# A change to a kernel

A Trainium2 kernel in Tile for eight cores. Each change is traced through the code before it is run; then its result is given, and at the end why.

## The inputs

From the reference program:

~~~python
D_MODEL = 1024
BATCH = 1
SEQ = 2048
DEPTH = 1
CONV_CH = D_MODEL // 4
CONV_GROUPS = 4
CONV_WIDTH = 31
RET_VDIM = 64
RET_KDIM = RET_VDIM // 2
RET_HEADS = (3 * D_MODEL // 8) // RET_VDIM
RET_CHUNK = 128
ATT_HDIM = 64
ATT_HEADS = (3 * D_MODEL // 8) // ATT_HDIM
DILATED_BRANCHES = ((128, 1), (512, 4), (2048, 16))
ATT_BLOCK = 128
N_BUCKETS = 32
MAX_DISTANCE = 2048
D_FF = 4 * D_MODEL
EPS = 1e-6
ROPE_BASE = 10000.0
NEG_INF = -1e30
RET_W = RET_HEADS * RET_VDIM
ATT_W = ATT_HEADS * ATT_HDIM
MIX_W = CONV_CH + RET_W + ATT_W
IN_SIZES = (2 * CONV_CH, RET_HEADS * RET_KDIM, RET_HEADS * RET_KDIM, RET_W, RET_W, ATT_W, ATT_W, ATT_W)
IN_W = sum(IN_SIZES)
IN_SPLITS = [sum(IN_SIZES[:i + 1]) for i in range(len(IN_SIZES) - 1)]
kernel_name = "hybrid_conv_retention_dilated_attn"
F32 = jnp.float32
_drawn_inputs = setup_float32
def setup_float32(seed: int = 0) -> dict:
    key = jax.random.key(0)
    ks = jax.random.split(key, 15)
    nrm = lambda k, shape: jax.random.normal(k, shape, F32)
    return {
        "x": nrm(ks[0], (BATCH, SEQ, D_MODEL)),
        "norm1_g": 1.0 + 0.02 * nrm(ks[1], (DEPTH, D_MODEL)),
        "w_in": nrm(ks[2], (DEPTH, D_MODEL, IN_W)) * D_MODEL ** -0.5,
        "conv_w": nrm(ks[3], (DEPTH, CONV_WIDTH, CONV_CH)) * CONV_WIDTH ** -0.5,
        "conv_b": 0.02 * nrm(ks[4], (DEPTH, CONV_CH)),
        "conv_g": 1.0 + 0.02 * nrm(ks[5], (DEPTH, CONV_CH)),
        "ret_g": 1.0 + 0.02 * nrm(ks[6], (DEPTH, RET_W)),
        "q_g": 1.0 + 0.02 * nrm(ks[7], (DEPTH, ATT_HDIM)),
        "k_g": 1.0 + 0.02 * nrm(ks[8], (DEPTH, ATT_HDIM)),
        "w_out": nrm(ks[9], (DEPTH, MIX_W, D_MODEL)) * MIX_W ** -0.5,
        "norm2_g": 1.0 + 0.02 * nrm(ks[10], (DEPTH, D_MODEL)),
        "w_ff1": nrm(ks[11], (DEPTH, D_MODEL, D_FF)) * D_MODEL ** -0.5,
        "w_ff2": nrm(ks[12], (DEPTH, D_FF, D_MODEL)) * D_FF ** -0.5,
        "rel_bias": 0.1 * nrm(ks[13], (N_BUCKETS, ATT_HEADS)),
    }
def setup_float32(seed=0):
    import zlib
    import numpy as np
    out = dict(_drawn_inputs(seed))
    spreads = {}
    factors = {'norm1_g': 3.174,
     'conv_b': 19.315,
     'conv_g': 60.84,
     'ret_g': 7.328,
     'q_g': 8.0,
     'k_g': 8.0,
     'norm2_g': 10.65,
     'rel_bias': 23.417}
    for name, (base, spread) in spreads.items():
        noise = np.random.default_rng([zlib.crc32(name.encode()), seed]).standard_normal(out[name].shape)
        drawn = base * np.exp(spread * noise) if base else spread * noise
        out[name] = __import__('jax').numpy.asarray(drawn.astype(out[name].dtype))
    for name, factor in factors.items():
        out[name] = (out[name] * factor).astype(out[name].dtype)
    return out
def setup_inputs():
    return {k: jnp.asarray(v).astype(jnp.bfloat16) for k, v in setup_float32(0).items()}
~~~

## The kernel

This version passes the check below.

~~~python
import math
import ml_dtypes
import numpy as np
import concourse.bass as bass
from concourse import mybir
BF = mybir.dt.bfloat16
F32 = mybir.dt.float32
AF = mybir.ActivationFunctionType
ALU = mybir.AluOpType
AX = mybir.AxisListType
SEQ, D = 2048, 1024
NEG = -1.0e30
EPS = 1e-6
GROUPS = [list(range(8))]
C_CONV, C_RQ, C_RK, C_RV, C_RG, C_AQ, C_AK, C_AV = 0, 512, 704, 896, 1280, 1664, 2048, 2432
TA, TB, TCP, TD, TE, TN = 0, 384, 896, 1088, 1280, 1536
def input_shard_spec():
    return {}
def _bucket(dist):
    dist = np.asarray(dist)
    nf = np.maximum(dist, 1).astype(np.float32)
    large = 16 + (np.log(nf / np.float32(16)) / np.float32(math.log(2048 / 16)) * np.float32(16)).astype(np.int32)
    large = np.minimum(large, 31)
    return np.where(dist < 16, dist, large)
def _tables():
    gam = 1.0 - 2.0 ** (-5.0 - np.arange(6, dtype=np.float64))
    sc = 32.0 ** -0.5
    p = np.arange(128)
    ncst = 1 + 128 + 12 + 16 + 2
    cst = np.zeros((8, 128, ncst), np.float32)
    inv = 1.0 / (10000.0 ** np.linspace(0.0, 1.0, 16))
    for c in range(8):
        cst[c, :, 0] = 1.0 if c > 0 else 0.0
        for t in range(2):
            ang = (256 * c + 128 * t + p)[:, None] * inv[None, :]
            cst[c, :, 1 + 32 * t:1 + 32 * t + 32] = np.repeat(np.cos(ang), 2, axis=1)
            s = np.repeat(np.sin(ang), 2, axis=1)
            s[:, 0::2] *= -1
            cst[c, :, 65 + 32 * t:65 + 32 * t + 32] = s
        cst[c, :, 129:135] = gam[None, :] ** (127 - p)[:, None] * sc
        cst[c, :, 135:141] = gam[None, :] ** (p + 1)[:, None]
        for s_ in range(2):
            h = np.minimum(p // 32 + 4 * s_, 5)
            for r in range(8):
                if r < c:
                    cst[c, :, 141 + 2 * r + s_] = gam[h] ** (256.0 * (c - 1 - r))
            cst[c, :, 157 + s_] = gam[h] ** 128
    i = np.arange(128)
    diff = i[None, :] - p[:, None]
    dec = np.where(diff[:, None, :] >= 0, gam[None, :, None] ** np.maximum(diff, 0)[:, None, :], 0.0) * sc
    dec = dec.astype(ml_dtypes.bfloat16).reshape(128, 768)
    oh = np.zeros((8, 33, TN), np.float32)
    def put(c, base, dist, dil, ok):
        ok = ok & (dist >= 0) & (dist <= 128)
        b = _bucket(np.clip(dist, 0, 128) * dil)
        for n in range(len(dist)):
            if ok[n]:
                oh[c, b[n], base + n] = 1.0
            else:
                oh[c, 32, base + n] = NEG
    for c in range(8):
        x = np.arange(384)
        put(c, TA, 383 - x, 1, np.full(384, c > 0))
        x = np.arange(512)
        put(c, TB, 255 - x, 1, np.full(512, True))
        x = np.arange(192)
        put(c, TCP, 128 + 64 * (c % 2) - (x - 63), 4, np.full(192, c > 1))
        put(c, TD, 64 * (c % 2) - (x - 63), 4, np.full(192, True))
        x = np.arange(256)
        put(c, TE, 16 * c - (x - 15), 16, np.full(256, True))
    oh = oh.astype(ml_dtypes.bfloat16)
    bo = (np.equal.outer(p // 64, p // 64) / 64.0).astype(ml_dtypes.bfloat16)
    ident = np.eye(128).astype(ml_dtypes.bfloat16)
    fold = np.tile(np.eye(32), (4, 1)).astype(ml_dtypes.bfloat16)
    mats = np.concatenate([bo, ident, fold], axis=1)
    return cst, dec, oh, mats
def kernel(tc, ins, outs):
    nc = tc.nc
    PE, V, A, G, SP = nc.tensor, nc.vector, nc.scalar, nc.gpsimd, nc.sync
    cst_np, dec_np, oh_np, mats_np = _tables()
    cst_d = nc.inline_tensor(cst_np, name="cst")
    dec_d = nc.inline_tensor(dec_np, name="dec")
    oh_d = nc.inline_tensor(oh_np, name="ohd")
    mats_d = nc.inline_tensor(mats_np, name="mats")
    NCST = cst_np.shape[2]
    x_d = ins["x"][0]
    w_in = ins["w_in"][0].rearrange("(k p) c -> p k c", p=128)
    w_out = ins["w_out"][0].rearrange("(k p) c -> p k c", p=128)
    w_ff1 = ins["w_ff1"][0].rearrange("(k p) c -> p k c", p=128)
    w_ff2 = ins["w_ff2"][0].rearrange("(k p) c -> p k c", p=128)
    out_v = outs[0][0].rearrange("(R n r) d -> r n R d", R=8, r=4)
    from contextlib import ExitStack
    es = ExitStack()
    with es:
        E3 = {mybir.EngineType.SP, mybir.EngineType.Pool, mybir.EngineType.PE}
        es.enter_context(tc.manual_schedule(engines=E3))
        pp = es.enter_context(tc.sbuf_pool(name="persist", bufs=1))
        ps = es.enter_context(tc.psum_pool(name="ps", bufs=1))
        dr = es.enter_context(tc.tile_pool(name="dr", bufs=1, space=bass.MemoryType.DRAM))
        def mm_ps(shape=None, dt=F32):
            return ps.tile(shape or [128, 512], dt, tag="mm", bufs=2, name="mm")
        def cv_ps():
            return ps.tile([128, 512], F32, tag="cv", bufs=1, name="cv")
        def s_ps():
            return ps.tile([128, 1024], F32, tag="S", bufs=2, name="S")
        def tp_ps(shape):
            return ps.tile(shape, BF, tag="tp", bufs=1, name="tp")
        pid = SP.partition_id()
        A.add_instruction(mybir.InstLoadActFuncSet(act_func_set_id=6, name=nc.get_next_instruction_name(), engine=mybir.EngineType.Activation))
        xsp = pp.tile([128, 2, D], BF, name="xsp")
        wo = pp.tile([128, 8, D], BF, name="wo")
        mixT = pp.tile([128, 8, 256], BF, name="mixT")
        mats = pp.tile([128, 288], BF, name="mats_t")
        bones, ident, fold = mats[:, 0:128], mats[:, 128:256], mats[:, 256:288]
        gall = pp.tile([128, 128], F32, name="gall")
        one = pp.tile([128, 1], F32, name="one")
        gal2 = pp.tile([128, 16], F32, name="gal2")
        epst = pp.tile([128, 1], F32, name="epst")
        st_ss = pp.tile([128, 8], F32, name="st_ss")
        st_ln = pp.tile([128, 8], F32, name="st_ln")
        st_r = pp.tile([128, 8], F32, name="st_r")
        junk = pp.tile([128, 64], BF, name="junk")
        ep = tc.tile_pool(name="early", bufs=1)
        ea = ep.__enter__()
        wp = tc.tile_pool(name="win", bufs=1, side="right")
        e = wp.__enter__()
        xs = e.tile([128, 2, D], BF, name="xs")
        xh = e.tile([32, D], BF, name="xh")
        cst = e.tile([128, NCST], F32, name="cst_t")
        oh = e.tile([33, TN], BF, tag="oh", name="oh_t")
        vecs = e.tile([128, 128], BF, name="vecs")
        vecs2 = e.tile([32, 128], BF, name="vecs2")
        relx = e.tile([33, 6], BF, name="relx")
        V.memset(vecs[:], 0.0)
        V.memset(relx[:], 1.0)
        V.memset(vecs2[:], 0.0)
        V.memset(epst[:], EPS)
        V.memset(one[:], 1.0)
        wk = e.tile([128, 8, 384], BF, tag="wA", name="wk")
        wv = e.tile([128, 8, 384], BF, tag="wB", name="wv")
        wr = e.tile([128, 8, 768], BF, name="wr")
        wq = e.tile([128, 8, 384], BF, tag="wq", bufs=1, name="wq")
        wcv = e.tile([128, 8, 512], BF, name="wcv")
        decT = e.tile([128, 6, 128], BF, name="decT")
        def rows(dst, r0, n, ap, eng=G):
            eng.dma_start(out=dst[r0:r0 + n, :], in_=ap.rearrange("o (r f) -> (o r) f", f=128))
        for t in range(2):
            SP.dma_start(out=xs[:, t, :], in_=x_d[bass.ds(pid * 256 + 128 * t, 128), :])
        SP.dma_start(out=xh[:], in_=x_d[bass.ds(((pid + 7) % 8) * 256 + 224, 32), :])
        SP.dma_start(out=cst[:], in_=cst_d[bass.ds(pid, 1), :, :].rearrange("o p c -> (o p) c"))
        SP.dma_start(out=wk[:], in_=w_in[:, :, C_AK:C_AK + 384])
        SP.dma_start(out=oh[:], in_=oh_d[bass.ds(pid, 1), :, :].rearrange("o p c -> (o p) c"))
        SP.dma_start(out=wv[:], in_=w_in[:, :, C_AV:C_AV + 384])
        SP.dma_start(out=wq[:], in_=w_in[:, :, C_AQ:C_AQ + 384])
        SP.dma_start(out=wcv[:], in_=w_in[:, :, C_CONV:C_CONV + 512])
        SP.dma_start(out=wr[:], in_=w_in[:, :, C_RQ:C_RQ + 768])
        G.dma_start(out=mats[:], in_=mats_d[:, :])
        rows(vecs, 0, 8, ins["norm1_g"], A)
        cw = ins["conv_w"][0]
        for tap in range(4):
            nr = 8 if tap < 3 else 7
            (A, G)[tap % 2].dma_start(out=vecs[32:32 + 8 * nr, 32 * tap:32 * tap + 32], in_=bass.AP(cw.tensor, cw.offset + 256 * tap, [[1024, nr], [32, 8], [1, 32]]))
        for r, n in ((8, "q_g"), (9, "k_g")):
            G.dma_start(out=vecs[r:r + 1, :].rearrange("o (two f) -> o two f", two=2), in_=ins[n][:, :].unsqueeze(1).to_broadcast([1, 2, 64]))
        G.dma_start(out=relx[0:32, :], in_=ins["rel_bias"][:, :])
        rows(vecs2, 0, 8, ins["norm2_g"])
        rows(vecs2, 8, 2, ins["conv_b"])
        rows(vecs2, 10, 2, ins["conv_g"])
        rows(vecs2, 12, 3, ins["ret_g"])
        T = ea.tile([128, 1280, 6], BF, name="T")
        bdA = e.tile([128, 2, 4, 64], BF, name="bdA")
        bdB = e.tile([64, 2, 2, 64], BF, name="bdB")
        G.memset(T[:, 640:896, :], NEG)
        G.memset(bdA[:], 0.0)
        G.memset(bdB[:], 0.0)
        def rstd(ss, ln, r):
            n = ss.shape[0]
            A.activation(ln, ss, AF.Ln, bias=epst[0:n, :])
            A.activation(r, ln, AF.Exp, scale=-0.5)
        def bc(ap, n):
            return ap.unsqueeze(2).to_broadcast([ap.shape[0], ap.shape[1], n])
        def sig(src, n, tag):
            ex = e.tile([128, 512], F32, tag="sig", bufs=3, name="sig")[:, 0:n]
            V.tensor_scalar(ex, src, -43.0, None, op0=ALU.max)
            A.activation(ex, ex, AF.Exp, scale=-1.0)
            A.activation(ex, ex, AF.Ln, bias=one[:])
            A.activation(ex, ex, AF.Exp, scale=-1.0)
            return ex
        V.memset(junk[:], 0.0)
        def keep(n, w=512):
            warm = cv_ps()
            for _ in range(n):
                PE.matmul(warm[:, 0:w], lhsT=junk[:, 0:1].to_broadcast([128, 128]), rhs=junk[:, 0:1].to_broadcast([128, w]), start=True, stop=True)
        keep(18)
        kvs = e.tile([128, 2, 128], F32, name="kvs")
        V.memset(kvs[:], 0.0)
        h, hh = xs, xh
        hT = e.tile([128, 8, 288], BF, name="hT")
        dump = mixT[:, 0:4, :].rearrange("p k t -> p (k t)")
        dump2 = mixT[:, 4:8, :].rearrange("p k t -> p (k t)")
        with tc.manual_schedule(engines={mybir.EngineType.DVE, mybir.EngineType.Activation}):
            vid = V.partition_id()
            A.activation(dump, xs[:, 0, :], AF.Square, scale=1.0 / 32, accum_out=st_ss[:, 0:1])
            rstd(st_ss[:, 0:1], st_ln[:, 0:1], st_r[:, 0:1])
            V.tensor_tensor_reduce(out=dump2, in0=xs[:, 1, :], in1=xs[:, 1, :], scale=1.0 / 1024, scalar=0.0, op0=ALU.mult, op1=ALU.add, accum_out=st_ss[:, 1:2])
            A.activation(dump[0:32, :], xh[:], AF.Square, scale=1.0 / 32, accum_out=st_ss[0:32, 2:3])
            V.tensor_scalar(h[:, 0, :], xs[:, 0, :], st_r[:, 0:1], None, op0=ALU.mult)
            rstd(st_ss[:, 1:2], st_ln[:, 1:2], st_r[:, 1:2])
            rstd(st_ss[0:32, 2:3], st_ln[0:32, 2:3], st_r[0:32, 2:3])
            V.tensor_scalar(h[:, 1, :], xs[:, 1, :], st_r[:, 1:2], None, op0=ALU.mult)
            V.tensor_scalar(hh[:], xh[:], st_r[0:32, 2:3], cst[0:32, 0:1], op0=ALU.mult, op1=ALU.mult)
        gtp = tp_ps([128, 128])
        PE.transpose(gtp[:], vecs[:], ident)
        V.tensor_copy(gall[:], gtp[:])
        kg8 = e.tile([128, 1], F32, name="kg8")
        V.tensor_scalar(kg8[:], gall[:, 8:9], 0.125, None, op0=ALU.mult)
        for k2 in range(4):
            tp = (tp_ps if k2 % 2 else lambda sh: mm_ps(sh, BF))([128, 2, 288])
            for k in range(2):
                kk = 2 * k2 + k
                for t in range(2):
                    PE.transpose(tp[:, k, 32 + 128 * t:160 + 128 * t], h[:, t, 128 * kk:128 * kk + 128], ident)
                PE.transpose(tp[:, k, 0:32], hh[:, 128 * kk:128 * kk + 128], ident[0:32, 0:32])
            keep(1)
            V.tensor_scalar(hT[:, 2 * k2, :], tp[:, 0, :], gall[:, 2 * k2:2 * k2 + 1], None, op0=ALU.mult)
            A.activation(hT[:, 2 * k2 + 1, :], tp[:, 1, :], AF.Copy, scale=gall[:, 2 * k2 + 1:2 * k2 + 2])
        hTh = [hT[:, k, 32:288] for k in range(8)]
        hTp = [hT[:, k, 32:288].rearrange("p (j a r) -> p r a j", j=16, a=4) for k in range(8)]
        bt = mm_ps()
        for n in range(12):
            PE.matmul(bt[:, 6 * n:6 * n + 6], lhsT=oh[:, 128 * n:128 * n + 128], rhs=relx[:], start=True, stop=True)
        bts = e.tile([128, 12, 6], BF, name="bts")
        V.tensor_copy(bts[:].rearrange("p n h -> p (n h)"), bt[:, 0:72])
        kvall = e.tile([128, 8, 128], BF, name="kvall")
        kall = ea.tile([128, 8, 768], BF, name="kall")
        vall = dr.tile([SEQ, 384], BF, name="vall")
        wp_ = e.tile([128, 64, 32], BF, name="wp_")
        G.tensor_tensor(wp_[:], bc(gall[:, 32:96], 32), fold.unsqueeze(1).to_broadcast([128, 64, 32]), op=ALU.mult)
        xw = e.tile([128, 8, 286], BF, name="xw")
        hcd = dr.tile([256, 292], BF, name="hcd")
        ccx = tc.collective(replica_groups=GROUPS, shared_outs=[kall[:], vall[:], kvall[:]], sems=3)
        cc = ccx.__enter__()
        def qk_proj(w):
            pq = s_ps()
            for b in range(3):
                for k in range(8):
                    PE.matmul(pq[:, 256 * b:256 * b + 256], lhsT=w[:, k, 128 * b:128 * b + 128], rhs=hTp[k], start=k == 0, stop=k == 7)
            sq = e.tile([128, 768], BF, tag="sq", bufs=1, name="sq")
            A.activation(sq[:, 0:512], pq[:, 0:512], AF.Square)
            A.activation(sq[:, 512:768], pq[:, 512:768], AF.Square)
            return pq, sq
        def qk_norm(st, dst, g, rev):
            pq, sq = st
            res = None
            for c0, n in ((0, 512), (512, 256)):
                pm = mm_ps()
                PE.matmul(pm[:, 0:n], lhsT=bones, rhs=sq[:, c0:c0 + n], start=True, stop=True)
                ln = e.tile([128, 512], F32, tag="sig", bufs=3, name="qln")
                A.activation(ln[:, 0:n], pm[:, 0:n], AF.Ln, bias=epst[:])
                A.activation(ln[:, 0:n], ln[:, 0:n], AF.Exp, scale=-0.5)
                m = n // 64
                o = dst[:].rearrange("p b (r x) -> p (b r) x", r=4)[:, c0 // 64:c0 // 64 + m]
                res = V.scalar_tensor_tensor(o[:, :, ::-1] if rev else o, in0=pq[:, c0:c0 + n].rearrange("p (m x) -> p m x", m=m), scalar=g, in1=ln[:, 0:n].rearrange("p (m x) -> p m x", m=m), op0=ALU.mult, op1=ALU.mult)
            return res
        hc = e.tile([128, 2, 292], BF, name="hc")
        V.memset(hc[:, :, 288:292], 0.0)
        def glu_mm(cb):
            pg = s_ps()
            for half in (1, 0):
                for k in range(8):
                    PE.matmul(pg[:, 512 * half:512 * half + 288], lhsT=wcv[:, k, 256 * half + 128 * cb:256 * half + 128 * cb + 128], rhs=hT[:, k, :], start=k == 0, stop=k == 7)
            ex = sig(pg[:, 512:800], 288, "c")
            return lambda: V.tensor_tensor(hc[:, cb, 0:288], pg[:, 0:288], ex, op=ALU.mult)
        conv_st, conv_q = {}, []
        def conv_gen():
            for cb in range(2):
                pc = cv_ps()
                for r in range(8):
                    for q in range(4):
                        g = 4 * cb + q
                        PE.matmul(pc[32 * q:32 * q + 32, 0:256], lhsT=wp_[:, 8 * r + g, :], rhs=xw[:, g, 2 + 4 * r:258 + 4 * r], start=r == 0, stop=r == 7, skip_group_check=True)
                    if r < 7:
                        yield
                cv = e.tile([128, 256], F32, tag="cvb", bufs=2, name="cvb")
                A.activation(cv[:], pc[:, 0:256], AF.Identity, bias=gal2[:, 8 + cb:9 + cb])
                sq = e.tile([128, 256], BF, tag="csq", bufs=2, name="csq")
                A.activation(sq[:], cv[:], AF.Square)
                conv_st[cb] = (cv, sq)
                yield
        conv_it = conv_gen()
        def conv(n):
            for _ in range(n):
                next(conv_it, None)
        def conv_norm(cb):
            cv, sq = conv_st[cb]
            pm = mm_ps()
            PE.matmul(pm[:, 0:256], lhsT=bones, rhs=sq[:], start=True, stop=True)
            ln = e.tile([128, 512], F32, tag="sig", bufs=3, name="qln")[:, 0:256]
            A.activation(ln, pm[:, 0:256], AF.Ln, bias=epst[:])
            A.activation(ln, ln, AF.Exp, scale=-0.5)
            def second():
                V.scalar_tensor_tensor(cv[:], in0=cv[:], scalar=gal2[:, 10 + cb:11 + cb], in1=ln, op0=ALU.mult, op1=ALU.mult)
                if cb:
                    return
                third()
            def third():
                ex = sig(cv[:], 256, "c2")
                last = lambda: (V if cb else G).tensor_tensor(mixT[:, cb, :].rearrange("p (r n) -> p n r", r=4), cv[:].rearrange("p (n r) -> p n r", r=4), ex.rearrange("p (n r) -> p n r", r=4), op=ALU.mult)
                if cb:
                    return last
                last()
            return (second, third) if cb else second
        def tm(w, c0, n, t, alloc=None):
            pq = (alloc or mm_ps)()
            for k in range(8):
                PE.matmul(pq[:, 0:n], lhsT=hTh[k][:, 128 * t:128 * t + 128], rhs=w[:, k, c0:c0 + n], start=k == 0, stop=k == 7)
            return pq
        kT = ea.tile([128, 3, 256], BF, name="kT")
        qT = ea.tile([128, 3, 256], BF, name="qT")
        vh = ea.tile([128, 2, 384], BF, name="vh")
        kst = qk_proj(wk)
        pv = tm(wv, 0, 384, 0)
        V.tensor_copy(vh[:, 0, :], pv[:, 0:384])
        qk_norm(kst, kT, gall[:, 9:10], False)
        pv = tm(wv, 0, 384, 1)
        V.tensor_copy(vh[:, 1, :], pv[:, 0:384])
        inc = cc.remote_dma_broadcast_einops(kall[:], kT[:].rearrange("p b t -> p (b t)"), remote_sem=cc.sems[0], repeat="R p f -> S p R f")
        cc.wait_inc(cc.sems[0], inc, acquire=[kall[:]])
        vdst = vall[:].rearrange("(R t p) f -> t R p f", R=8, t=2)
        inc = 0
        for t in range(2):
            inc += cc.remote_dma_broadcast_einops(vdst[t], vh[:, t, :], remote_sem=cc.sems[1], repeat="R p f -> S R p f")
        cc.wait_inc(cc.sems[1], inc, acquire=[vall[:]])
        tbl = dr.tile([TN, 6], BF, name="tbl")
        SP.dma_start(out=tbl[:].rearrange("(n p) h -> p n h", p=128), in_=bts[:])
        wrg = e.tile([128, 8, 384], BF, tag="wA", name="wrg")
        SP.dma_start(out=wrg[:], in_=w_in[:, :, C_RG:C_RG + 384])
        SP.dma_start(out=decT[:].rearrange("p h i -> p (h i)"), in_=dec_d[:, :])
        tt = tbl[:].tensor
        def skew(r0, n, col, width, off, dims):
            SP.dma_start(
                out=T[r0:r0 + n, col:col + width, :].rearrange("p w h -> p (w h)"),
                in_=bass.AP(tt, off * 6, dims + [[1, 6 * width]]))
        def skews(i):
            if i < 2:
                for rl in range(2):
                    skew(64 * rl, 64, 896 * i, 128, TA + 3 - 2 * i - rl, [[24, 4], [96, 16]])
                    skew(64 * rl, 64, 896 * i + 128, 256, TB + 3 - 2 * i - rl, [[24, 4], [96, 16]])
            else:
                for rl in range(2):
                    skew(64 * rl, 64, 384, 128, TCP, [[6, 4], [24, 16]])
                    skew(64 * rl, 64, 512, 128, TD, [[6, 4], [24, 16]])
                    for a in range(4):
                        skew(64 * rl + 16 * a, 16, 640 + 128 * (1 - a % 2), 128, TE, [[6, 16]])
        skews(0)
        skews(2)
        rot = e.tile([128, 2, 2, 192], BF, name="rot")
        qd = e.tile([128, 2, 192], BF, name="qd")
        kd = e.tile([128, 2, 192], BF, name="kd")
        rv = e.tile([128, 2, 384], BF, name="rv")
        sg = e.tile([128, 2, 384], F32, name="sg")
        def rotary(t, pq, mid1=lambda: None, mid2=lambda: None):
            src = pq[:, 0:384].rearrange("p (h i) -> p h i", h=12)
            s4 = pq[:, 0:384].rearrange("p (h i two) -> p h i two", h=12, two=2)
            C = cst[:, 1 + 32 * t:33 + 32 * t].unsqueeze(1).to_broadcast([128, 12, 32])
            S = cst[:, 65 + 32 * t:97 + 32 * t].rearrange("p (i two) -> p i two", two=2)
            a = e.tile([128, 12, 32], F32, tag="rota", bufs=1, name="rota")
            b = e.tile([128, 12, 16, 2], F32, tag="rotb", bufs=1, name="rotb")
            V.tensor_tensor(a[:], src, C, op=ALU.mult)
            mid1()
            for two in range(2):
                V.tensor_tensor(b[:, :, :, two], s4[:, :, :, 1 - two], S[:, :, two].unsqueeze(1).to_broadcast([128, 12, 16]), op=ALU.mult)
            mid2()
            V.tensor_tensor(rot[:, t].rearrange("p w f -> p (w f)"), a[:].rearrange("p h i -> p (h i)"), b[:].rearrange("p h i two -> p (h i two)"), op=ALU.add)
            V.tensor_tensor(kd[:, t, :].rearrange("p (h i) -> p h i", h=6), rot[:, t, 1, :].rearrange("p (h i) -> p h i", h=6), bc(cst[:, 129:135], 32), op=ALU.mult)
        def qdec(t):
            G.tensor_tensor(qd[:, t, :].rearrange("p (h i) -> p h i", h=6), rot[:, t, 0, :].rearrange("p (h i) -> p h i", h=6), bc(cst[:, 135:141], 32), op=ALU.mult)
        def gate_mm(t):
            pg = tm(wrg, 0, 384, t, (lambda: ps.tile([128, 512], F32, tag="tp", bufs=1, name="tp")) if t else cv_ps)
            ex = sig(pg[:, 0:384], 384, "g")
            return lambda: V.tensor_tensor(sg[:, t, :], pg[:, 0:384], ex, op=ALU.mult)
        es.enter_context(tc.manual_schedule(engines={mybir.EngineType.DVE, mybir.EngineType.Activation}))
        qst = qk_proj(wq)
        hc0 = glu_mm(0)
        g2 = tp_ps([128, 32])
        PE.transpose(g2[:], vecs2[:], ident[0:32, 0:32])
        V.tensor_copy(gal2[:], g2[:, 0:16])
        pk = tm(wr, 0, 384, 0)
        rotary(0, pk, hc0)
        pv = tm(wr, 384, 384, 0)
        A.copy(rv[:, 0, :], pv[:, 0:384])
        qdec(0)
        qk_norm(qst, qT, kg8[:], True)
        hc1 = glu_mm(1)
        k4 = ea.tile([128, 2, 2, 768], BF, name="k4")
        k1 = ea.tile([128, 1, 768], BF, name="k1")
        for pc_, base in ((0, (vid // 2 + 3) % 4), (1, vid // 2)):
            V.tensor_copy(k4[:, pc_], kall[:, bass.ds(base * 2, 2), :])
        V.tensor_copy(k1[:], kall[:, bass.ds((vid + 7) % 8, 1), :])
        k4_ = k4[:].rearrange("p c r (b t) -> p c r b t", b=3)
        k1_ = k1[:].rearrange("p o (b t) -> p (o b) t", b=3)
        g0 = gate_mm(0)
        hc1()
        g1 = gate_mm(1)
        g0()
        pk = tm(wr, 0, 384, 1)
        rotary(1, pk, mid2=g1)
        pv = tm(wr, 384, 384, 1)
        A.copy(rv[:, 1, :], pv[:, 0:384])
        qdec(1)
        rTa = e.tile([128, 2, 3, 128], BF, name="rTa")
        rTb = e.tile([64, 2, 3, 128], BF, name="rTb")
        def rtrans(t):
            tp = (mm_ps([128, 6, 128], BF) if t else tp_ps([128, 6, 128]))
            for n, src in enumerate((rot[:, t, 0, :], rot[:, t, 1, :], qd[:, t, :])):
                PE.transpose(tp[:, n, :], src[:, 0:128], ident)
            for n, src in enumerate((rot[:, t, 0, :], rot[:, t, 1, :], qd[:, t, :])):
                PE.transpose(tp[0:64, 3 + n, :], src[:, 128:192], ident)
            def ev():
                A.copy(rTa[:, t], tp[:, 0:3])
                A.copy(rTb[:, t], tp[0:64, 3:6])
            return ev
        scT = e.tile([128, 2, 6, 128], BF, tag="oh", name="scT")
        def scores(q):
            hs = [q, q + 4] if q < 2 else [q]
            pc = cv_ps()
            for n, hd in enumerate(hs):
                for t in range(2):
                    src = rTa if hd < 4 else rTb
                    rr = slice(32 * q, 32 * q + 32)
                    PE.matmul(pc[:, 256 * n + 128 * t:256 * n + 128 * t + 128], lhsT=src[rr, t, 1, :], rhs=src[rr, t, 0, :], start=True, stop=True)
            m = len(hs)
            A.copy(scT[:, :, q::4, :].rearrange("p t h i -> p h t i") if m == 2 else scT[:, :, q, :], pc[:, 0:256 * m].rearrange("p (h t i) -> p h t i", h=m, t=2) if m == 2 else pc[:, 0:256].rearrange("p (t i) -> p t i", t=2))
            for hd in hs:
                G.tensor_tensor(scT[:, :, hd, :], scT[:, :, hd, :], decT[:, hd, :].unsqueeze(1).to_broadcast([128, 2, 128]), op=ALU.mult)
        blk = pid // 2
        pblk = (blk + 3) % 4
        prv = (pid + 7) % 8
        v16 = ea.tile([128, 16, 384], BF, name="v16")
        v4 = ea.tile([128, 2, 4, 384], BF, name="v4")
        v1 = ea.tile([128, 384], BF, name="v1")
        SP.dma_start(out=v1[:], in_=vall[bass.ds(prv * 256 + 128, 128), :])
        SP.dma_start(out=v4[:, 0].rearrange("p r f -> p (r f)"), in_=vall[bass.ds(pblk * 512, 512), :].rearrange("(j r) f -> j (r f)", r=4))
        SP.dma_start(out=v4[:, 1].rearrange("p r f -> p (r f)"), in_=vall[bass.ds(blk * 512, 512), :].rearrange("(j r) f -> j (r f)", r=4))
        for cb in range(2):
            SP.dma_start(out=hcd[128 * cb:128 * cb + 128, :], in_=hc[:, cb, :])
        SP.dma_start(out=v16[:].rearrange("p r f -> p (r f)"), in_=vall[:].rearrange("(j r) f -> j (r f)", r=16))
        skews(1)
        for tap in range(4):
            SP.dma_start(out=xw[32 * tap:32 * tap + 32, :, :], in_=bass.AP(hcd[:].tensor, tap, [[292, 32], [32 * 292, 8], [1, 286]]))
        SP.dma_start(out=wo[:], in_=w_out)
        def states():
            tmp = e.tile([128, 1536], F32, tag="wB", name="pfx")[:, 0:1024].rearrange("p (r f) -> p r f", r=8)
            G.tensor_tensor(tmp.rearrange("p r (s f) -> p (r s) f", s=2), kvall[:].rearrange("p r (s f) -> p (r s) f", s=2), bc(cst[:, 141:157], 64), op=ALU.mult)
            G.tensor_tensor(tmp[:, 0:4, :], tmp[:, 0:4, :], tmp[:, 4:8, :], op=ALU.add)
            G.tensor_tensor(tmp[:, 0:2, :], tmp[:, 0:2, :], tmp[:, 2:4, :], op=ALU.add)
            stt = e.tile([128, 2, 128], F32, name="stt")
            G.tensor_tensor(stt[:, 0, :], tmp[:, 0, :], tmp[:, 1, :], op=ALU.add)
            for s_ in range(2):
                G.tensor_scalar(stt[:, 1, 64 * s_:64 * s_ + 64], stt[:, 0, 64 * s_:64 * s_ + 64], cst[:, 157 + s_:158 + s_], None, op0=ALU.mult)
            G.tensor_tensor(stt[:, 1, :], stt[:, 1, :], kvs[:, 0, :], op=ALU.add)
            for q in range(4):
                rr = slice(32 * q, 32 * q + 32)
                G.tensor_copy(bdA[rr, :, q, :], stt[rr, :, 0:64])
                if q < 2:
                    G.tensor_copy(bdB[rr, :, q, :], stt[rr, :, 64:128])
        ro = e.tile([128, 2, 384], BF, name="ro")
        def ret_out(t):
            po = cv_ps()
            for hd in range(6):
                PE.matmul(po[:, 64 * hd:64 * hd + 64], lhsT=scT[:, t, hd, :], rhs=rv[:, t, 64 * hd:64 * hd + 64], start=hd == 0, stop=False, skip_group_check=True)
            PE.matmul(po[:, 0:256], lhsT=rTa[:, t, 2, :], rhs=bdA[:, t].rearrange("p q f -> p (q f)"), start=False, stop=False, skip_group_check=True)
            PE.matmul(po[:, 256:384], lhsT=rTb[:, t, 2, :], rhs=bdB[:, t].rearrange("p q f -> p (q f)"), start=False, stop=True, skip_group_check=True)
            rsb = e.tile([128, 384], F32, tag=("rota", "rotb")[t], bufs=1, name="rsb")
            A.copy(rsb[:], po[:, 0:384])
            rs = e.tile([128, 3, 6], F32, tag="rs", bufs=2, name="rs")
            sq = e.tile([128, 384], F32, tag="rsq", bufs=1, name="rsq")
            A.activation(sq[:], rsb[:], AF.Square, scale=0.125)
            def first():
                V.tensor_reduce(rs[:, 0, :], sq[:].rearrange("p (h f) -> p h f", h=6), axis=AX.X, op=ALU.add)
            def second():
                rstd(rs[:, 0, :], rs[:, 1, :], rs[:, 2, :])
                G.tensor_tensor(sg[:, t, :].rearrange("p (h f) -> p h f", h=6), sg[:, t, :].rearrange("p (h f) -> p h f", h=6), bc(rs[:, 2, :], 64), op=ALU.mult)
            def third():
                V.tensor_tensor(ro[:, t, :], rsb[:], sg[:, t, :], op=ALU.mult)
            return first, second, third
        def ret_T():
            tp = tp_ps([128, 3, 256])
            for b in range(3):
                for t in range(2):
                    PE.transpose(tp[:, b, 128 * t:128 * t + 128], ro[:, t, 128 * b:128 * b + 128], ident)
            for b in range(3):
                V.tensor_scalar(mixT[:, 2 + b, :].rearrange("p (r n) -> p n r", r=4), tp[:, b, :].rearrange("p (n r) -> p n r", r=4), gal2[:, 12 + b:13 + b], None, op0=ALU.mult)
        ao = ea.tile([128, 2, 384], BF, name="ao")
        nm = ea.tile([128, 12], F32, name="nm")
        sm = ea.tile([128, 12], F32, name="sm")
        rc = ea.tile([128, 12], F32, name="rc")
        kv_ = kall[:].rearrange("p r (b t) -> p r b t", b=3)
        st_P, st_T, st_N = {}, {}, {}
        def att_s(p):
            i, b = divmod(p, 3)
            Ss = [s_ps(), s_ps()]
            o1, o4, o16 = (0, 384, 640) if i == 0 else (512, 0, 256)
            rows_ = [(S, slice(64 * n, 64 * n + 64)) for n, S in enumerate(Ss)]
            for S, pr in rows_:
                PE.matmul(S[:, o1 + 128:o1 + 384], lhsT=qT[pr, b, 128 * i:128 * i + 128], rhs=kT[pr, b, :].rearrange("p (r a j) -> p j a r", r=4, a=4), start=True, stop=True)
            for S, pr in rows_:
                PE.matmul(S[:, o1:o1 + 128], lhsT=qT[pr, b, 128 * i:128 * i + 128], rhs=k1_[pr, b, :].rearrange("p (r a j) -> p j a r", r=4, a=4)[:, 8:16], start=True, stop=True)
            for pc_ in range(2):
                for S, pr in rows_:
                    for rl in range(2):
                        r = 2 * i + rl
                        PE.matmul(S[64 * rl:64 * rl + 64, o4 + 128 * pc_:o4 + 128 * pc_ + 128], lhsT=qT[pr, b, 64 * r:64 * r + 64],
                                  rhs=k4_[pr, pc_, :, b, 64 * r:64 * r + 64].rearrange("p R (a j) -> p R j a", a=4), start=True, stop=True)
            for S, pr in rows_:
                for g in range(4):
                    c0 = 128 * i + 32 * g
                    k0 = 128 * i + 64 * (g // 2) + 32 * (1 - g % 2)
                    PE.matmul(S[32 * g:32 * g + 32, o16:o16 + 256], lhsT=qT[pr, b, c0:c0 + 32],
                              rhs=kv_[pr, :, b, k0:k0 + 32].rearrange("p R (s j) -> p s R j", s=2), start=True, stop=True)
            return Ss
        def att_red(p):
            Ss = att_s(p)
            for n in range(2):
                u = 2 * p + n
                i, hd = divmod(u, 6)
                ns = e.tile([128, 1536], F32, tag="wq", bufs=1, name="nsq")[:, 0:896] if u % 4 == 3 else ea.tile([128, 896], F32, tag="ns", bufs=3, name="ns")[:]
                V.tensor_tensor_reduce(out=ns, in0=Ss[n][:, 0:896], in1=T[:, 384 * i:384 * i + 896, hd], scale=-1.0, scalar=3.0e38, op0=ALU.add, op1=ALU.min, accum_out=nm[:, u:u + 1])
                st_N[u] = ns
        def att_exp(p):
            for u in (2 * p, 2 * p + 1):
                ns = st_N[u]
                P = ea.tile([128, 896], BF, tag="P", bufs=4, name="P")
                A.activation(P[:], ns, AF.Exp, bias=nm[:, u:u + 1], scale=-1.0, accum_out=sm[:, u:u + 1])
                st_P[u] = P
        def att_t(u):
            tp = tp_ps([128, 7, 128]) if u % 2 == 0 else mm_ps([128, 7, 128], BF)
            for n in range(7):
                PE.transpose(tp[:, n, :], st_P[u][:, 128 * n:128 * n + 128], ident)
            PT = ea.tile([128, 7, 128], BF, tag="PT", bufs=4, name="PT")
            if u % 2 and u < 6:
                A.copy(PT[:], tp[:])
            else:
                V.tensor_copy(PT[:], tp[:])
            st_T[u] = PT
        def att_v(p):
            po = mm_ps()
            i, b = divmod(p, 3)
            c1, c4, c16 = (0, 3, 5) if i == 0 else (4, 0, 2)
            V.reciprocal(rc[:, 2 * p:2 * p + 2], sm[:, 2 * p:2 * p + 2])
            for m in range(2):
                PT = st_T[2 * p + m]
                f = slice(64 * (2 * b + m), 64 * (2 * b + m) + 64)
                o = slice(64 * m, 64 * m + 64)
                PE.matmul(po[:, o], lhsT=PT[:, c1, :], rhs=v1[:, f], start=m == 0, stop=False, skip_group_check=True)
                for n in range(2):
                    PE.matmul(po[:, o], lhsT=PT[:, c1 + 1 + n, :], rhs=vh[:, n, f], start=False, stop=False, skip_group_check=True)
                for n in range(2):
                    for rl in range(2):
                        PE.matmul(po[64 * rl:64 * rl + 64, o], lhsT=PT[:, c4 + n, 64 * rl:64 * rl + 64], rhs=v4[:, n, 2 * i + rl, f], start=False, stop=False, skip_group_check=True)
                for s_ in range(2):
                    for g in range(4):
                        rho = 4 * (2 * (1 - g % 2) + s_) + 2 * i + g // 2
                        PE.matmul(po[32 * g:32 * g + 32, o], lhsT=PT[:, c16 + s_, 32 * g:32 * g + 32], rhs=v16[:, rho, f], start=False, stop=s_ == 1, skip_group_check=True)
            V.tensor_tensor(ao[:, i, 128 * b:128 * b + 128].rearrange("p (m f) -> p m f", m=2), po[:, 0:128].rearrange("p (m f) -> p m f", m=2), bc(rc[:, 2 * p:2 * p + 2], 64), op=ALU.mult)
        def att_o(i, b0, b1, alt=False):
            n = b1 - b0
            tp = ps.tile([128, 3, 128], BF, tag="cv", bufs=1, name="cv") if alt else tp_ps([128, 3, 128])
            for b in range(b0, b1):
                PE.transpose(tp[:, b - b0, :], ao[:, i, 128 * b:128 * b + 128], ident)
            for rl in range(2):
                dst = mixT[:, 5 + b0:5 + b1, 128 * i + 64 * rl:128 * i + 64 * rl + 64].rearrange("p b (j a) -> p b a j", a=4)
                V.tensor_copy(dst, tp[:, 0:n, 64 * rl:64 * rl + 64][:, :, ::-1].rearrange("p b (a j) -> p b a j", a=4))
        def att_tt(p):
            att_t(2 * p)
            att_t(2 * p + 1)
        keep(1)
        att_red(0)
        rtrans(0)()
        rt1 = rtrans(1)
        kvp = mm_ps()
        for t in range(2):
            for hd in range(6):
                q0, s_ = 32 * (hd % 4), hd // 4
                PE.matmul(kvp[q0:q0 + 32, t * 128 + 64 * s_:t * 128 + 64 * s_ + 64], lhsT=kd[:, t, 32 * hd:32 * hd + 32], rhs=rv[:, t, 64 * hd:64 * hd + 64], start=True, stop=True)
        keep(3)
        att_exp(0)
        rt1()
        V.tensor_copy(kvs[:, :, 0:64], kvp[:, 0:256].rearrange("p (t f) -> p t f", t=2)[:, :, 0:64])
        V.tensor_copy(kvs[0:64, :, 64:128], kvp[0:64, 0:256].rearrange("p (t f) -> p t f", t=2)[:, :, 64:128])
        kvc = e.tile([128, 128], BF, name="kvc")
        for s_ in range(2):
            V.scalar_tensor_tensor(kvc[:, 64 * s_:64 * s_ + 64], in0=kvs[:, 0, 64 * s_:64 * s_ + 64], scalar=cst[:, 157 + s_:158 + s_], in1=kvs[:, 1, 64 * s_:64 * s_ + 64], op0=ALU.mult, op1=ALU.add)
        inc = cc.remote_dma_broadcast_einops(kvall[:], kvc[:], remote_sem=cc.sems[2], repeat="R p f -> S p R f")
        cc.wait_inc(cc.sems[2], inc, acquire=[kvall[:]])
        ccx.__exit__(None, None, None)
        att_red(1)
        keep(1)
        scores(0)
        att_tt(0)
        att_exp(1)
        for r in range(4):
            SP.dma_start(out=xsp[64 * (r % 2):64 * (r % 2) + 64, r // 2, :], in_=x_d[bass.ds(pid * 256, 256), :].rearrange("(n r) d -> r n d", r=4)[r])
        att_red(2)
        scores(1)
        att_v(0)
        scores(2)
        scores(3)
        states()
        att_tt(1)
        att_exp(2)
        att_red(3)
        att_v(1)
        att_tt(2)
        att_exp(3)
        conv(8)
        att_red(4)
        att_v(2)
        att_tt(3)
        att_exp(4)
        r1, r2, r3 = ret_out(0)
        cn = conv_norm(0)
        att_red(5)
        att_o(0, 0, 3)
        att_v(3)
        att_tt(4)
        att_exp(5)
        conv(8)
        r1()
        r2()
        op = [None, None]
        def outproj(t, ks, first, last):
            if first:
                op[t] = s_ps()
            for hf in range(2):
                cs = slice(512 * hf, 512 * hf + 512)
                for k in ks:
                    PE.matmul(op[t][:, cs], lhsT=mixT[:, k, 128 * t:128 * t + 128], rhs=wo[:, k, cs], start=first and k == ks[0], stop=last and k == ks[-1])
            if last:
                for hf in range(2):
                    cs = slice(512 * hf, 512 * hf + 512)
                    V.tensor_tensor(h2[:, t, cs], op[t][:, cs], xsp[:, t, cs], op=ALU.add)
        def resid(t):
            V.tensor_tensor(x2[:, t, :], op[t][:], xsp[:, t, :], op=ALU.add)
        outproj(0, (5, 6, 7), True, False)
        att_tt(5)
        cn()
        q1, q2, q3 = ret_out(1)
        q1()
        q2()
        r3()
        att_v(4)
        att_v(5)
        cn, cn1 = conv_norm(1)
        cn()
        keep(1)
        att_o(1, 0, 3)
        outproj(0, (0,), False, False)
        outproj(1, (0,), True, False)
        q3()
        cn2 = cn1()
        outproj(1, (5,), False, False)
        ret_T()
        outproj(1, (6, 7), False, False)
        cn2()
        outproj(0, (2, 3, 4), False, False)
        wp.__exit__(None, None, None)
        mp = es.enter_context(tc.tile_pool(name="mid", bufs=1, side="right", reuse_waits="tile"))
        x2 = mp.tile([128, 2, D], F32, name="x2")
        h2 = mp.tile([128, 2, D], BF, name="h2")
        h2T = mp.tile([128, 8, 256], BF, name="h2T")
        w2p = es.enter_context(tc.tile_pool(name="w2a", bufs=1, side="right", reuse_waits="tile"))
        w1p = tc.tile_pool(name="w1", bufs=1, side="right", reuse_waits="tile")
        w1q = w1p.__enter__()
        w1, w2 = [], []
        slots = [w1q.tile([128, 8, 512], BF, name=f"w1_{j}") for j in range(8)]
        for j, q in enumerate((0, 4, 5, 6, 3, 7, 1, 2)):
            SP.dma_start(out=slots[q][:], in_=w_ff1[:, :, 512 * j:512 * j + 512])
            w1.append(slots[q])
        for j in range(2):
            t_ = w2p.tile([128, 4, 1024], BF, name=f"w2_{j}")
            (SP.dma_start(out=t_[:], in_=w_ff2[:, 4 * j:4 * j + 4, :]))
            w2.append(t_)
        def h2tr(t, hf):
            tp = tp_ps([128, 4, 128]) if hf else ps.tile([128, 4, 128], BF, tag="cv", bufs=1, name="cv")
            for k in range(4):
                PE.transpose(tp[:, k, :], h2[:, t, 512 * hf + 128 * k:512 * hf + 128 * k + 128], ident)
            if hf and t:
                for k in range(4, 8):
                    A.activation(h2T[:, k, 128 * t:128 * t + 128], tp[:, k - 4, :], AF.Copy, scale=gal2[:, k:k + 1])
            else:
                V.tensor_tensor(h2T[:, 4 * hf:4 * hf + 4, 128 * t:128 * t + 128], tp[:], bc(gal2[:, 4 * hf:4 * hf + 4], 128), op=ALU.mult)
        pfs = {}
        def ff1(f2, t0, nt):
            if f2 not in pfs:
                pfs[f2] = s_ps() if f2 in (2, 3) else mm_ps()
            pf = pfs[f2]
            for n in range(2):
                f = 2 * f2 + n
                for k in range(8):
                    PE.matmul(pf[:, 256 * n + 128 * t0:256 * n + 128 * (t0 + nt)], lhsT=w1[f // 4][:, k, 128 * (f % 4):128 * (f % 4) + 128], rhs=h2T[:, k, 128 * t0:128 * (t0 + nt)], start=k == 0, stop=k == 7)
        outproj(0, (1,), False, True)
        outproj(1, (2, 3, 4), False, False)
        h2tr(0, 0)
        h2tr(0, 1)
        outproj(1, (1,), False, True)
        resid(0)
        ff1(0, 0, 1)
        ff1(1, 0, 1)
        for hf in range(2):
            h2tr(1, hf)
        ff1(2, 0, 1)
        resid(1)
        ff1(3, 0, 1)
        ep.__exit__(None, None, None)
        lp = es.enter_context(tc.tile_pool(name="late", bufs=1, reuse_waits="tile"))
        for j in range(2, 8):
            t_ = lp.tile([128, 4, 1024], BF, name=f"w2_{j}")
            (SP.dma_start(out=t_[:], in_=w_ff2[:, 4 * j:4 * j + 4, :]))
            w2.append(t_)
        for t in range(2):
            A.activation(xsp[:, t, :], x2[:, t, :], AF.Square, scale=1.0 / 32, accum_out=st_ss[:, 4 + t:5 + t])
            A.activation(st_ln[:, 4 + t:5 + t], st_ss[:, 4 + t:5 + t], AF.Ln, bias=epst[:])
            A.activation(st_r[:, 4 + t:5 + t], st_ln[:, 4 + t:5 + t], AF.Exp, scale=-1.0)
        act = lp.tile([128, 32, 256], BF, name="act")
        for f2 in range(16):
            if f2 < 4:
                ff1(f2, 1, 1)
            else:
                ff1(f2, 0, 2)
            pf = pfs[f2]
            rl_ = lp.tile([128, 512], F32, tag="relu", bufs=2, name="relu")
            A.activation(rl_[:], pf[:, 0:512], AF.Relu)
            V.tensor_tensor(act[:, 2 * f2:2 * f2 + 2, :].rearrange("p f t -> p (f t)"), rl_[:], rl_[:], op=ALU.mult)
        w1p.__exit__(None, None, None)
        op_ = es.enter_context(tc.tile_pool(name="outp", bufs=1, side="right", reuse_waits="tile"))
        pieces = [(0, 0, 512), (0, 512, 512), (1, 0, 256), (1, 256, 256), (1, 512, 256), (1, 768, 256)]
        ost = [op_.tile([128, p[2]], BF, name=f"ost{n}") for n, p in enumerate(pieces)]
        og = [op_.tile([128, 8, p[2]], BF, name=f"og{n}") for n, p in enumerate(pieces)]
        with tc.collective(replica_groups=GROUPS, shared_outs=[o[:] for o in og], sems=len(pieces)) as cc:
            for n, (t, c0, w) in enumerate(pieces):
                po = s_ps()
                cs = slice(c0, c0 + w)
                for f in range(32):
                    PE.matmul(po[:, 0:w], lhsT=act[:, f, 128 * t:128 * t + 128], rhs=w2[f // 4][:, f % 4, cs], start=f == 0, stop=f == 31)
                V.scalar_tensor_tensor(ost[n][:], in0=po[:, 0:w], scalar=st_r[:, 4 + t:5 + t], in1=x2[:, t, cs], op0=ALU.mult, op1=ALU.add)
                inc = cc.remote_dma_broadcast_einops(og[n][:], ost[n][:], remote_sem=cc.sems[n], repeat="R p f -> S p R f")
                cc.wait_inc(cc.sems[n], inc, acquire=[og[n][:]])
                for rl in range(2):
                    SP.dma_start(out=out_v[2 * t + rl][:, :, cs], in_=og[n][64 * rl:64 * rl + 64])
~~~

## The check

Each version is built for the chip and then run in the instruction-level simulator with its race detector on. The run must end, and the outputs must be finite and agree with the reference within bounds. A version can fail by a data race, a semaphore race, a deadlock, NaN or inf, wrong values, a read of memory that it has not written, or a refusal by the build. The simulator fills memory that was never written with NaN and refuses most reads of bytes that still belong to an earlier tile. Tile gives a tile its slot at its first write; tiles of one tag take their slots in the order in which the code first writes them, while other ready work may be reordered; a deadlock over slots is found when the kernel is built.

## Change 1, to the kernel above

~~~diff
--- before.py
+++ after.py
@@ -421,16 +421,15 @@
                 A.copy(rTb[:, t], tp[0:64, 3:6])
             return ev
         scT = e.tile([128, 2, 6, 128], BF, tag="oh", name="scT")
-        def scores(q):
-            hs = [q, q + 4] if q < 2 else [q]
+        def scores(hs):
             pc = cv_ps()
             for n, hd in enumerate(hs):
                 for t in range(2):
                     src = rTa if hd < 4 else rTb
-                    rr = slice(32 * q, 32 * q + 32)
+                    rr = slice(32 * (hd % 4), 32 * (hd % 4) + 32)
                     PE.matmul(pc[:, 256 * n + 128 * t:256 * n + 128 * t + 128], lhsT=src[rr, t, 1, :], rhs=src[rr, t, 0, :], start=True, stop=True)
-            m = len(hs)
-            A.copy(scT[:, :, q::4, :].rearrange("p t h i -> p h t i") if m == 2 else scT[:, :, q, :], pc[:, 0:256 * m].rearrange("p (h t i) -> p h t i", h=m, t=2) if m == 2 else pc[:, 0:256].rearrange("p (t i) -> p t i", t=2))
+            st = hs[1] - hs[0]
+            A.copy(scT[:, :, hs[0]:hs[1] + 1:st, :].rearrange("p t h i -> p h t i"), pc[:].rearrange("p (h t i) -> p h t i", h=2, t=2))
             for hd in hs:
                 G.tensor_tensor(scT[:, :, hd, :], scT[:, :, hd, :], decT[:, hd, :].unsqueeze(1).to_broadcast([128, 2, 128]), op=ALU.mult)
         blk = pid // 2
@@ -482,7 +481,7 @@
                 rstd(rs[:, 0, :], rs[:, 1, :], rs[:, 2, :])
                 G.tensor_tensor(sg[:, t, :].rearrange("p (h f) -> p h f", h=6), sg[:, t, :].rearrange("p (h f) -> p h f", h=6), bc(rs[:, 2, :], 64), op=ALU.mult)
             def third():
-                V.tensor_tensor(ro[:, t, :], rsb[:], sg[:, t, :], op=ALU.mult)
+                (V if t else G).tensor_tensor(ro[:, t, :], rsb[:], sg[:, t, :], op=ALU.mult)
             return first, second, third
         def ret_T():
             tp = tp_ps([128, 3, 256])
@@ -595,21 +594,19 @@
         cc.wait_inc(cc.sems[2], inc, acquire=[kvall[:]])
         ccx.__exit__(None, None, None)
         att_red(1)
-        keep(1)
-        scores(0)
+        scores((0, 4))
         att_tt(0)
         att_exp(1)
         for r in range(4):
             SP.dma_start(out=xsp[64 * (r % 2):64 * (r % 2) + 64, r // 2, :], in_=x_d[bass.ds(pid * 256, 256), :].rearrange("(n r) d -> r n d", r=4)[r])
         att_red(2)
-        scores(1)
+        scores((1, 5))
+        states()
         att_v(0)
-        scores(2)
-        scores(3)
-        states()
         att_tt(1)
         att_exp(2)
         att_red(3)
+        scores((2, 3))
         att_v(1)
         att_tt(2)
         att_exp(3)
@@ -623,11 +620,14 @@
         att_red(5)
         att_o(0, 0, 3)
         att_v(3)
-        att_tt(4)
         att_exp(5)
         conv(8)
+        att_tt(4)
+        att_tt(5)
         r1()
         r2()
+        cn()
+        r3()
         op = [None, None]
         def outproj(t, ks, first, last):
             if first:
@@ -643,12 +643,9 @@
         def resid(t):
             V.tensor_tensor(x2[:, t, :], op[t][:], xsp[:, t, :], op=ALU.add)
         outproj(0, (5, 6, 7), True, False)
-        att_tt(5)
-        cn()
         q1, q2, q3 = ret_out(1)
         q1()
         q2()
-        r3()
         att_v(4)
         att_v(5)
         cn, cn1 = conv_norm(1)
~~~

### Trace

1. Hunks in order.
   - `scores` takes a head list. It touches the `cv` bank (bufs=1), `scT`, row slices of `rTa`/`rTb`, and the evacuating copy.
   - `third` in `ret_out` runs on GpSimd for t=0 and touches `ro`, `rsb` (tag `rota`) and `sg`.
   - `keep(1)` is removed. The calls become `scores((0, 4))`, `scores((1, 5))`, `scores((2, 3))`, and `states()` moves before `att_v(0)`.
   - `att_tt(4)` moves after `att_exp(5)` and `conv(8)`, and `att_tt(5)` follows it. This touches tags `P`, `PT`, `tp`, `mm`.
   - `cn()` and `r3()` move before `outproj(0, (5, 6, 7), True, False)`. This touches tag `sig`, `mixT[:, 0]` and `ro[:, 0]`.

2. Does the copy's slice match the heads? For (0,4), st=4 and `0:5:4` gives 0, 4. For (1,5), `1:6:4` gives 1, 5. For (2,3), st=1 and `2:4:1` gives 2, 3. Each destination is [128, 2, 2, 128] after the rearrange, and `pc[:]` with h=2, t=2 gives the same shape. All 512 fp32 columns of `pc` are written: n=0,t=0 at 0, n=0,t=1 at 128, n=1,t=0 at 256, n=1,t=1 at 384. All six heads are covered once. The shapes close.

3. Are the operand rows right? `rtrans` puts heads 0 to 3 in `rTa` (source columns 0:128) and heads 4 and 5 in rows 0:64 of `rTb`. `rr = slice(32 * (hd % 4), ...)` gives:
   - (0,4): head 0 at rows 0:32 of `rTa`, head 4 at rows 0:32 of `rTb`.
   - (1,5): both at rows 32:64.
   - (2,3): head 2 at rows 64:96, head 3 at rows 96:128 of `rTa`.
   The values are those of the right heads.

4. What does the third call do on the PE array? Each matmul has K=32 and M=128, so its row tile is fixed by the operands' start partition. Calls (0,4) and (1,5) keep one row tile for all four matmuls. Call (2,3) issues, in order:
   - head 2, t=0: row tile 64, bank `cv`, columns 0:128.
   - head 2, t=1: row tile 64, columns 128:256.
   - head 3, t=0: row tile 96, same bank, columns 256:384.
   - head 3, t=1: row tile 96, columns 384:512.
   All outputs cover partitions 0 to 127, so all four quadrants of the one 2 KiB bank are shared between the two row tiles.

5. Does anything order head 2's second matmul before head 3's first? There is no intervening instruction on another engine between them; the `A.copy` comes after all four. The only order is the TensorE queue. The Trainium skill (TensorE: Matmul & The Clock Gate) states that tiles with distinct row groups run concurrently, starting about 4 ns apart, and that the next LDWEIGHTS is pulled ahead when row groups differ. Completion in program order does not stop the overlap. The PSUM page states that different row tiles may not access one PSUM bank at the same time, that software must see to it, and that two such writes into one bank × quadrant raise the collision: error 1004 at 4 or more fp32 columns. Here each matmul has 128 columns. Disjoint columns do not help. Tile's dependencies leave two TensorE instructions with queue order only, which does not cover row tiles.

6. Does another place in the kernel do the same harmlessly? In `att_s`, the slices `64 * n` with n=0 and 1 write `Ss[0]` and `Ss[1]`, separate two-bank tiles, so each bank sees one row tile. In `ret_out`, the `rTb` matmul has K=64 at rows 0:64 next to K=128 matmuls, which use those same rows and so do not sit on a disjoint row tile. `kvp` and `conv_gen` have K=128 and differ only in output columns of the array. In the old `scores(q)`, all matmuls of one call used `32 * q`, and heads 2 and 3 had separate calls with the ACT copy of the `cv` bank between them. That separation is what is gone. The suspicion stands.

7. Between calls: `scores((1, 5))` reuses `cv` after `scores((0, 4))`. Its first write waits for the previous tile's release, which depends on `A.copy`. The removed `keep(1)` carried no data. This closes.

8. `states()` earlier: it reads `kvall` after `cc.wait_inc(cc.sems[2], inc, acquire=[kvall[:]])`, and `kvs`, written earlier by V. The `wB` slot was last `wv`, read by `tm` long before. GpSimd now does the prefix work before the head 2 and 3 decay multiplications. The broadcast input `kvc` comes from V and precedes both, so no cycle forms. `bdA` and `bdB` are still written before `ret_out(0)`.

9. GpSimd `third`: `ro`, `rsb` and `sg` are all SBUF, so the engine is legal. `sg[:, 0]` was last written on GpSimd in `second`, and Tile orders it. `rota` is not reallocated afterwards, since `ret_out(1)` uses `rotb`. `ro[:, 0]` is read only in `ret_T`, later.

10. Slots. `P` has bufs=4: `att_exp(5)` needs the slots of u=6 and 7, whose reader `att_tt(3)` precedes it, and u=8 and 9 stay live beside 10 and 11. That is exactly four. `PT` has bufs=4: u=8 to 11 are live together, and u=6 and 7 were read by `att_v(3)` before. `mm` has bufs=2: `att_t(9)` and `att_t(11)` are each evacuated by a V copy that needs nothing later. `tp` alternates in the same way. No deadlock.

11. `cn()` moved up: it needs `cv` and `ln` from `conv_norm(0)`, already issued, and `gal2`. Its `sig` tile is one of three, and the users before it have their readers placed earlier. `mixT[:, 0]` is read by `outproj(0, (0,), ...)` later. `rsq` with bufs=1 is rewritten in `ret_out(1)` after `r1()` has read it. These close.

12. Weighing: the slot and ordering moves close, and the values would be right if the matmuls were serial. The fault is in `scores((2, 3))`: row tiles 64 and 96 write back to back into all quadrants of one `cv` bank with no wait between. It is met on every schedule, since PE is in manual order and the two are adjacent. The forecast is a PSUM bank conflict between TensorE writes, reported as a data race. What remains uncertain is only whether the simulator flags this pair.

Verdict before the run: it fails with a data race (chance of passing: 9 in 100).

### Result

The version failed with a data race.

~~~text
concourse.bass_interp.WorkerRaceCondition: Worker process crashed during simulation: 2 (exit code 1), 3 (exit code 1), 4 (exit code 1), 5 (exit code 1), 6 (exit code 1), 7 (exit code 1), 8 (exit code 1)
Worker 2 raised bass_rust.PsumBankConflict: PSUM bank conflict (core 1): PE WRITE(cv_856) and the earlier PE WRITE(cv_856) both use PSUM bank 0, partitions 0-31, and nothing orders them: the earlier instruction is PE instruction #768 and engine PE is only synchronized with PE instructions through #636. PSUM collision: two Tensor Engine matmuls from different row tiles (stationary operands at SBUF partitions 64 and 96, tiling mode 32x128) write the same PSUM bank quadrant (partitions 0-127 and 0-127) without ordering. The PE array runs different row tiles of one tiling mode concurrently; on trn [cut]
Prior Instruction I-858 :  PE Matmult out=[dt.float32@cv_856_set+128:[[512, 128], [1, 128]]] in=[dt.bfloat16@rTa_562_set+49536:[[768, 32], [1, 128]], dt.bfloat16@rTa_562_set+49664:[[768, 32], [1, 128]]] start_tensor_calc=True stop_tensor_calc=True tile_size=(32, 128) tile_position=(64, 0) ldweights=False  layer=timed_kernel
Current Instruction I-859 :  PE Matmult out=[dt.float32@cv_856_set+256:[[512, 128], [1, 128]]] in=[dt.bfloat16@rTa_562_set+73728:[[768, 32], [1, 128]], dt.bfloat16@rTa_562_set+73856:[[768, 32], [1, 128]]] start_tensor_calc=True stop_tensor_calc=True tile_size=(32, 128) tile_position=(96, 0) ldweights=False  layer=timed_kernel
Prior Instruction Traceback:
File "kernel.py", line 609, in kernel
scores((2, 3))
File "kernel.py", line 430, in scores
PE.matmul(pc[:, 256 * n + 128 * t:256 * n + 128 * t + 128], lhsT=src[rr, t, 1, :], rhs=src[rr, t, 0, :], start=True, stop=True)
~~~

## Trying a fix

Steps 4 and 5 found it: `I-858` is head 2, `t=1` at row 64, columns 128:256 of `cv_856`; `I-859` is head 3, `t=0` at row 96, columns 256:384. The message is cut after "on trn". The two heads need separate banks.

~~~diff
--- before.py
+++ after.py
@@ -423,12 +423,13 @@
         scT = e.tile([128, 2, 6, 128], BF, tag="oh", name="scT")
         def scores(hs):
-            pc = cv_ps()
+            w = 256 if hs[0] % 4 == hs[1] % 4 else 512
+            pc = cv_ps() if w == 256 else s_ps()
             for n, hd in enumerate(hs):
                 for t in range(2):
                     src = rTa if hd < 4 else rTb
                     rr = slice(32 * (hd % 4), 32 * (hd % 4) + 32)
-                    PE.matmul(pc[:, 256 * n + 128 * t:256 * n + 128 * t + 128], lhsT=src[rr, t, 1, :], rhs=src[rr, t, 0, :], start=True, stop=True)
+                    PE.matmul(pc[:, w * n + 128 * t:w * n + 128 * t + 128], lhsT=src[rr, t, 1, :], rhs=src[rr, t, 0, :], start=True, stop=True)
             st = hs[1] - hs[0]
-            A.copy(scT[:, :, hs[0]:hs[1] + 1:st, :].rearrange("p t h i -> p h t i"), pc[:].rearrange("p (h t i) -> p h t i", h=2, t=2))
+            A.copy(scT[:, :, hs[0]:hs[1] + 1:st, :].rearrange("p t h i -> p h t i"), pc[:].rearrange("p (h x) -> p h x", h=2)[:, :, 0:256].rearrange("p h (t i) -> p h t i", t=2))
             for hd in hs:
                 G.tensor_tensor(scT[:, :, hd, :], scT[:, :, hd, :], decT[:, hd, :].unsqueeze(1).to_broadcast([128, 2, 128]), op=ALU.mult)
~~~

Head 2 now writes the first bank of an `S` tile and head 3 the second, so no bank sees both row tiles. PSUM stays at eight banks. The extra `S` tile waits for a reduction of `att_red(3)`, and `att_red(4)` then waits for its `A.copy`; both come earlier in program order, so no cycle forms. The copy reads two banks and skips the unwritten columns. A second fault hidden in the moved calls is the main risk. Chance of passing: 88 in 100.

The patched version passed the check.

The run confirms that separate banks remove the conflict; the patched version was not run on a chip. The patch cures the fault and keeps three calls with one `A.copy` each. It adds two dependencies: the extra `S` tile waits for a reduction of `att_red(3)`, and `att_red(4)` waits for that copy to free an `S` slot. One correction: "The two heads need separate banks" is too strong, since a wait between them, as before the change, serves too. The printed lines show no other place to mend.

## Why change 1 failed

The deciding rule comes from the Trainium skill (PSUM — Partial Sum Buffer): different row tiles may not write one bank and quadrant at the same time, and software has to order them. Before the change `scores(q)` used one row tile per call, and `A.copy` had to finish before the next call reused the one `cv` slot.

A chip would be harmed too: the page reports error 1004 at four or more fp32 columns, and these outputs have 128.

The trace in hindsight. The forecast of the trace was right, by the real cause. Steps 4 and 5 decided it, and the reported pair is the one that step 5 named. Step 12's open doubt, whether the simulator flags the pair, is settled by the message.

The run of the patched version showed no second fault. It keeps the GpSimd `third`, the early `states()`, and the moved `att_tt`, `cn()` and `r3()`, so the simulator's pass agrees with steps 8 to 11, though it tested none of those moves alone.

To carry over. When matmuls with K below 128 are regrouped to share one PSUM tile, list each operand's start partition. Writes from two different row tiles of one tiling mode need separate banks or separate quadrants of a bank, or a wait or an explicit drain between them; disjoint columns are not enough.
